# A change to a kernel

A Trainium2 kernel in raw Bass. Each change is traced through the code before it is run; then its result is given, and at the end why.

## The inputs

From the reference program:

~~~python
D_MODEL = 1024
BATCH = 1
SEQ = 256
DEPTH = 2
CHUNK = 64
Q_BLOCK = 128
ROPE_THETA = 10000.0
NORM_EPS = 1e-6
N_EVEN = (DEPTH + 1) // 2
N_ODD = DEPTH // 2
A_HEADS = D_MODEL // 128
A_HEAD_DIM = 64
A_LEFT_CHUNKS = 8
A_BAND = (A_LEFT_CHUNKS + 1) * CHUNK
A_MAX_REL = 256
A_WIDTH = A_HEADS * A_HEAD_DIM
B_HEADS = D_MODEL // 128
B_NOPE_DIM = 64
B_ROPE_DIM = 32
B_V_DIM = 64
B_Q_LORA = D_MODEL // 4
B_KV_LORA = D_MODEL // 8
B_WIDTH = B_HEADS * B_V_DIM
EVEN_IN = 3 * A_WIDTH + B_Q_LORA + B_KV_LORA + B_ROPE_DIM
EVEN_MIX = A_WIDTH + B_WIDTH
C_HEAD_DIM = 64
C_HEADS = D_MODEL // (2 * C_HEAD_DIM)
C_WIDTH = C_HEADS * 2 * C_HEAD_DIM
FF_DENSE = 2816
N_EXPERTS = 8
TOP_K = 2
FF_EXPERT = 3584
kernel_name = "hybrid_chunk_causal_relpos_mla_diffattn_moe"
_drawn_inputs = setup_inputs
def setup_inputs(seed: int = 0) -> dict:
    key = jax.random.key(seed)
    ks = iter(jax.random.split(key, 32))
    f32 = jnp.float32
    def w(shape, fan_in):
        return jax.random.normal(next(ks), shape, f32) * (fan_in ** -0.5)
    def gain(shape):
        return 1.0 + 0.02 * jax.random.normal(next(ks), shape, f32)
    x = jax.random.normal(next(ks), (BATCH, SEQ, D_MODEL), f32)
    offset = jax.random.randint(next(ks), (BATCH, 1), 0, 16, dtype=jnp.int32) * CHUNK
    positions = (offset + jnp.arange(SEQ, dtype=jnp.int32)[None, :]).astype(jnp.int32)
    return {
        "x": x,
        "positions": positions,
        "mix_norm_g": gain((DEPTH, D_MODEL)),
        "ffn_norm_g": gain((DEPTH, D_MODEL)),
        "w_in_even": w((N_EVEN, D_MODEL, EVEN_IN), D_MODEL),
        "rel_bias_a": 0.5 * jax.random.normal(next(ks), (N_EVEN, A_HEADS, 2 * A_MAX_REL + 1), f32),
        "q_norm_b": gain((N_EVEN, B_Q_LORA)),
        "w_uq_b": w((N_EVEN, B_Q_LORA, B_HEADS * (B_NOPE_DIM + B_ROPE_DIM)), B_Q_LORA),
        "kv_norm_b": gain((N_EVEN, B_KV_LORA)),
        "w_ukv_b": w((N_EVEN, B_KV_LORA, B_HEADS * (B_NOPE_DIM + B_V_DIM)), B_KV_LORA),
        "w_out_even": w((N_EVEN, EVEN_MIX, D_MODEL), EVEN_MIX),
        "w_in_odd": w((N_ODD, D_MODEL, 3 * C_WIDTH), D_MODEL),
        "lambda_q1": 0.1 * jax.random.normal(next(ks), (N_ODD, C_HEAD_DIM), f32),
        "lambda_k1": 0.1 * jax.random.normal(next(ks), (N_ODD, C_HEAD_DIM), f32),
        "lambda_q2": 0.1 * jax.random.normal(next(ks), (N_ODD, C_HEAD_DIM), f32),
        "lambda_k2": 0.1 * jax.random.normal(next(ks), (N_ODD, C_HEAD_DIM), f32),
        "subln_g": gain((N_ODD, 2 * C_HEAD_DIM)),
        "w_out_odd": w((N_ODD, C_WIDTH, D_MODEL), C_WIDTH),
        "w_gu_dense": w((N_EVEN, D_MODEL, 2 * FF_DENSE), D_MODEL),
        "w_down_dense": w((N_EVEN, FF_DENSE, D_MODEL), FF_DENSE),
        "w_router": w((N_ODD, D_MODEL, N_EXPERTS), D_MODEL),
        "w_gu_moe": w((N_ODD, N_EXPERTS, D_MODEL, 2 * FF_EXPERT), D_MODEL),
        "w_down_moe": w((N_ODD, N_EXPERTS, FF_EXPERT, D_MODEL), FF_EXPERT),
        "final_norm_g": gain((D_MODEL,)),
    }
def setup_inputs(seed=0):
    import zlib
    import numpy as np
    out = dict(_drawn_inputs(seed))
    spreads = {}
    factors = {'q_norm_b': 6.061, 'lambda_q2': 8.0, 'subln_g': 2.889, 'final_norm_g': 2.889}
    for name, (base, spread) in spreads.items():
        noise = np.random.default_rng([zlib.crc32(name.encode()), seed]).standard_normal(out[name].shape)
        drawn = base * np.exp(spread * noise) if base else spread * noise
        out[name] = __import__('jax').numpy.asarray(drawn.astype(out[name].dtype))
    for name, factor in factors.items():
        out[name] = (out[name] * factor).astype(out[name].dtype)
    return out
~~~

## The kernel

This version passes the check below. Parts that the changes do not touch are left out, as marked.

~~~python
import concourse.bass as bass
from concourse import mybir
from contextlib import ExitStack
import numpy as np
P = 128
D = 1024
S = 256
TT = S // P
KB = D // P
EVEN_IN = 1952
A_HEADS, A_DH, A_REL = 8, 64, 513
B_HEADS, B_NOPE, B_ROPE, B_V = 8, 64, 32, 64
# ... lines 13 to 16 left out
N_EXP, FF_EXP = 8, 3584
EPS = 1e-6
NEG = -1.0e30
A_SCALE = A_DH ** -0.5
B_SCALE = B_QK ** -0.5
C_SCALE = C_DH ** -0.5
LAMBDA_INIT = 0.8 - 0.6 * float(np.exp(-0.3))
# ... lines 24 to 31 stand in the diff
T_FFN = 14
N_FULL = FF_DENSE // CH
T_IN1 = T_FFN + 6 * N_FULL + 3
T_OUT1 = T_IN1 + 12
T_MOE = T_OUT1 + 4
M_CH = FF_EXP // CH
M_TILES = 6 * M_CH
IN0_ORDER = [3, 0, 1, 2]
TWO_PI = 2 * float(np.pi)
# ... lines 41 to 43 left out
def build(nc, a):
    F, R, I32 = mybir.dt.float32, mybir.dt.float32r, mybir.dt.int32
    ALU, ACT, AX = mybir.AluOpType, mybir.ActivationFunctionType, mybir.AxisListType
# ... lines 47 to 58 left out
    with ctx:
        def sb(name, shape, dt=F, where=ctx):
            return where.enter_context(nc.sbuf_tensor(name, shape, dt))
# ... lines 62 to 64 left out
        whi = [sb(f"whi{i}", [P, 2048], R) for i in range(SPLIT)]
        wlo = [sb(f"wlo{i}", [P, 2048], R) for i in range(SPLIT)]
        h = sb("h", [P, TT, D])
        gain_rows = sb("gain_rows", [4 * KB, P])
        gT = sb("gT", [P, 4 * KB])
        ident_r = sb("ident_r", [P, P], R)
        mask_r = sb("mask_r", [P, 64], R)
        consts = sb("consts_sb", [P, C_COLS])
        small_g = sb("small_g", [P, B_QL + B_KVL + C_DV])
        lam_in = sb("lam_in", [P, 4, C_DH])
        xn = sb("xn", [P, TT, D])
# ... lines 76 to 82 left out
        ms = sb("ms", [P, 32])
        rstd = sb("rstd", [P, 32])
        lam = sb("lam", [P, 8])
        mx = sb("mx", [P, 24, 4])
        nmx = sb("nmx", [P, 24, 4])
# ... lines 88 to 95 stand in the diff
        iota = consts[:, C_IOTA:C_IOTA + P]
# ... lines 97 to 102 stand in the diff
            xhi = sb("xhi", [P, KB, S], R, reuse)
            xlo = sb("xlo", [P, KB, S], R, reuse)
        with ExitStack() as reuse:
            qT = sb("qT", [P, KB, S], F, reuse)
            kT = sb("kT", [P, KB, S], F, reuse)
        hold = ctx.enter_context(nc.sbuf_tensor("hold_x", [P, 2 * KB * S], F))
        with ExitStack() as reuse:
# ... lines 110 to 113 left out
            qA = [sb(f"qA{i}", [P, 4, S], R, reuse) for i in range(2)]
            kA = [sb(f"kA{i}", [P, 4, S], R, reuse) for i in range(2)]
            bias = sb("bias", [P, A_HEADS, S], F, reuse)
            with ExitStack() as again:
                lat = sb("lat", [P, TT, B_QL + B_KVL], F, again)
                lhi = sb("lhi", [P, 3, S], R, again)
                llo = sb("llo", [P, 3, S], R, again)
# ... lines 121 to 130 left out
        with ExitStack() as reuse:
            vC = sb("vC", [P, TT, D], F, reuse)
            rotated = sb("rotated", [P, TT, D], F, reuse)
            qC = [sb(f"qC{i}", [P, KB, S], R, reuse) for i in range(2)]
            kC = [sb(f"kC{i}", [P, KB, S], R, reuse) for i in range(2)]
# ... lines 136 to 142 left out
        with ExitStack() as reuse:
            gain = [sb(f"gain{i}", [P, D], F, reuse) for i in range(2)]
            thi = sb("thi", [P, TT, D], R, reuse)
            tlo = sb("tlo", [P, TT, D], R, reuse)
            xghi = sb("xghi", [P, KB, P], R, reuse)
            xglo = sb("xglo", [P, KB, P], R, reuse)
            act_e = sb("act_e", [P, CH], F, reuse)
            hid_e = sb("hid_e", [P, CH], F, reuse)
            hehi = sb("hehi", [P, 4, P], R, reuse)
            helo = sb("helo", [P, 4, P], R, reuse)
            yhi = sb("yhi", [P, D], R, reuse)
            ylo = sb("ylo", [P, D], R, reuse)
            sel = sb("sel", [P, TT, P], R, reuse)
            selT = sb("selT", [P, S], R, reuse)
# ... lines 157 to 163 stand in the diff
            chosen = sb("chosen", [P, TT, 12], F, reuse)
            slot = sb("slot", [P, TT, 12], F, reuse)
            gate = sb("gate", [P, TT, 12], F, reuse)
            order = sb("order", [P, 16], F, reuse)
            order_i = sb("order_i", [P, 16], I32, reuse)
        ps = ctx.enter_context(nc.psum_tensor("ps", [P, 8, CH], F))
# ... lines 170 to 179 left out
        s_hiT, s_loT = sem("left_hi_ready"), sem("left_lo_ready")
# ... lines 181 to 192 left out
        s_logT, s_logS = sem("logitsT_full"), sem("logitsT_ready")
        s_wr, s_log, s_dlt, s_ex, s_cho, s_rank, s_order = [sem(n) for n in (
            "router_split", "logits_full", "second_minus_first", "second_exp", "choice_ready", "ranks_full", "passes_ready")]
        s_tok, s_tlo = sem("tokens_hi"), sem("tokens_split")
# ... lines 197 to 202 left out
        s_fin, s_out = sem("final_normed"), sem("stored")
        use, uses, fulls = {}, [0] * 8, [0] * 8
        def plan(key, bank, counted=True):
            use[key] = (bank, fulls[bank], uses[bank])
            fulls[bank] += 1
# ... lines 208 to 214 stand in the diff
        def plan_heads(name, groups):
            for g in range(groups):
                plan((name, g), 4 + g % 2)
        UNITS0, UNITS = A_HEADS + B_HEADS, A_HEADS + B_HEADS + C_HEADS
        plan_left(0)
        plan_columns("in0", 3, 0)
        plan_columns("in0", 0, 1)
        plan("lat0", 4, counted=False)
        plan("lat1", 5, counted=False)
# ... lines 224 to 265 left out
        LEFT = {0: 4, 1: 10, 2: 14, 3: 18, 5: 22}
# ... lines 267 to 273 left out
        def _(sp):
# ... lines 275 to 343 left out
            sp.wait_ge(s_order, 1)
# ... lines 345 to 349 left out
            for t in range(TT):
                sp.dma_start(a["out"][0, t * P:(t + 1) * P, :], xn[:, t, :]).then_inc(s_out, 16)
            sp.wait_ge(s_out, 16 * TT)
        @block.scalar
        def _(act):
            done = [0]
            act.dma_start(consts[:], a["consts"]).then_inc(s_consts, 16)
# ... lines 357 to 363 left out
            with nc.allow_non_contiguous_dma(reason="256 positions, the router's short rows"):
                act.dma_start(pos_i[:], a["positions"].rearrange("a (t p) -> p (a t)", p=P)).then_inc(s_pos, 16)
                act.dma_start(wr[:], a["w_router"][0].rearrange("(k p) n -> p k n", p=P)).then_inc(s_wr_in, 16)
            def split(n):
# ... lines 368 to 371 left out
                nc.scalar.activation(whi[n % SPLIT][:, 0:w], raw[n % RAW][:, 0:w], ACT.Copy).then_inc(s_hi, 1)
            def upto(n):
                while done[0] <= n:
                    split(done[0])
                    done[0] += 1
# ... lines 377 to 380 left out
            def left_hi(stage, groups=range(4)):
                for g in groups:
                    wait_full(act, ("left", stage, g))
# ... lines 384 to 390 left out
                    nc.scalar.activation(xhi[:, 2 * g:2 * g + 2, :], bank(("left", stage, g)).rearrange(
                        "p (k s) -> p k s", k=2), ACT.Copy).then_inc(s_hiT, 1)
# ... lines 393 to 397 left out
            def heads_hi(name, dst, groups):
                for g in range(groups):
                    wait_full(act, (name, g))
                    nc.scalar.activation(dst[:, 2 * g:2 * g + 2, :].rearrange("p k s -> p (k s)"), bank((name, g)),
                                         ACT.Copy).then_inc(s_qkhi, 1)
            act.wait_ge(s_consts, 16)
            nc.scalar.activation(ident_r[:], ident, ACT.Copy)
            nc.scalar.activation(mask_r[:], mask, ACT.Copy).then_inc(s_fr, 1)
# ... lines 406 to 434 left out
            nc.scalar.activation(lhi[:, 0:2, :], bank("lat0").rearrange("p (k s) -> p k s", k=2), ACT.Copy).then_inc(s_hiT, 1)
            wait_full(act, "lat1")
            nc.scalar.activation(lhi[:, 2, :], bank("lat1")[:, 0:S], ACT.Copy).then_inc(s_hiT, 1)
# ... lines 438 to 484 left out
            def probs_out(u, dst):
# ... lines 486 to 488 left out
                nc.scalar.activation(dst[u % 2][:, :], ps[:, 4 + u % 2, 0:384], ACT.Copy).then_inc(s_pT, 1)
            def left1_hi(groups):
                for g in groups:
                    act.wait_ge(s_mix, 4 * g + 4)
                    nc.scalar.activation(xhi[:, 2 * g:2 * g + 2, :].rearrange("p k s -> p (k s)"),
                                         xn[:, g // 2, g % 2 * CH:(g % 2 + 1) * CH], ACT.Copy).then_inc(s_hiT, 1)
# ... lines 495 to 510 left out
            def hid_hi(j, k=4):
                act.wait_ge(f_t, j + 1)
                nc.scalar.activation(hidhi[:, 0:k, :], ps[:, 4:6, :].rearrange("p b (k s) -> p (b k) s", k=2)[:, 0:k, :],
                                     ACT.Copy).then_inc(f_hhi, 1)
# ... lines 515 to 518 left out
            with act.Fori(1, N_FULL) as j:
                def split_next(r):
# ... lines 521 to 523 left out
                    nc.scalar.activation(whi[n % SPLIT][:, :], raw[n % RAW][:, :], ACT.Copy).then_inc(s_hi, 1)
# ... lines 525 to 538 left out
            upto(T_LAST + 5)
            hid_hi(LAST, 2)
            upto(T_LAST + 6)
            left_hi(3)
            squares(MIX1)
# ... lines 544 to 550 stand in the diff
            act.wait_ge(s_used, T_IN1 + 10)
            act.wait_ge(s_rstd, RSTD[MIX1])
            for t in range(TT):
                copy_out(("in1", 4, t), vC[:, t, 0:CH], scale=scale_of(MIX1, t))
            heads_hi("kC", kC[0], 4)
# ... lines 556 to 559 left out
            upto(T_OUT1 + 2)
            exponentials(UNITS0)
            for i in range(C_HEADS + 1):
# ... lines 563 to 567 left out
                if i:
# ... lines 569 to 572 left out
                    for t in range(TT):
                        col = SUBLN + C_HEADS * t + hd
                        last = nc.scalar.activation(junk[:, t, :], xn[:, t, hd * C_DV:(hd + 1) * C_DV], ACT.Square,
                                                    accum_out=ssq[:, col:col + 1])
                    last.then_inc(s_sqc, 1)
                if i >= 4:
                    nc.scalar.activation(xhi[:, i - 4, :], ps[:, 6 + (u - 1) % 2, S:2 * S], ACT.Copy).then_inc(c_hi, 1)
            for i, n in enumerate((2, 1)):
                act.wait_ge(c_t, i + 1)
                nc.scalar.activation(xhi[:, C_HEADS - 3 + 2 * i:C_HEADS - 3 + 2 * i + n, :].rearrange("p k s -> p (k s)"),
# ... lines 583 to 595 stand in the diff
                act.wait_ge(m_x, p + 1)
                nc.scalar.activation(xghi[:], ps[:, 6:8, :].rearrange("p b (k s) -> p (b k) s", k=4),
                                     ACT.Copy).then_inc(m_xhi, 1)
            def output_hi(p):
                act.wait_ge(m_auxr, p + 1)
                act.wait_ge(s_used, p * M_TILES + (T_MOE + M_TILES))
                nc.scalar.activation(yhi[:], ps[:, 3:5, :].rearrange("p b n -> p (b n)"), ACT.Copy,
                                     scale=gslot[:, 0:1]).then_inc(m_yhi, 1)
            def expert_pass(p, first):
                def split_tile(i, turns=0):
                    n = T_MOE + i
                    act.wait_ge(s_raw[n % RAW], p * (16 * M_CH) + turns * 16 + raw_count(n))
                    act.wait_ge(s_used, p * M_TILES + turns * 6 + (n - SPLIT + 1))
                    nc.scalar.activation(whi[n % SPLIT][:, :], raw[n % RAW][:, :], ACT.Copy).then_inc(s_hi, 1)
                def silu_e():
                    nc.scalar.activation(act_e[:], ps[:, 0, :], ACT.Silu).then_inc(m_act, 1)
                def hid_hi_e(j):
                    act.wait_ge(m_t, p * M_CH + j + 1)
                    nc.scalar.activation(hehi[:], ps[:, 2, :].rearrange("p (k s) -> p k s", k=4),
                                         ACT.Copy).then_inc(m_thi, 1)
# ... lines 616 to 620 left out
                act.wait_ge(s_used, p * M_TILES + (T_MOE + 2))
# ... lines 622 to 624 left out
                with act.Fori(1, M_CH) as j:
                    split_tile(6, turns=j - 1)
                    split_tile(7, turns=j - 1)
                    act.wait_ge(s_used, p * M_TILES + j * 6 + T_MOE)
# ... lines 629 to 637 left out
            act.wait_ge(s_order, 1)
# ... lines 639 to 645 left out
        def _(pool):
            steps = [0]
            def step(i):
                i.then_inc(s_pool, 1)
                steps[0] += 1
            def settle():
                pool.wait_ge(s_pool, steps[0])
# ... lines 653 to 662 left out
            pool.tensor_tensor(bias[0:64, :, 0:64], bias[0:64, :, 0:64],
                               spread(mask[0:64, :], [64, A_HEADS, 64], 1), ALU.add).then_inc(s_bias, 1)
# ... lines 665 to 688 left out
            for t in range(TT):
                x1, x2 = qB[:, t, :, 64:80], qB[:, t, :, 80:96]
                c, s = [spread(trig[:, i, t, 0:16], [P, B_HEADS, 16], 1) for i in (2, 3)]
                for i, (x, y) in enumerate(((x1, c), (x2, s), (x1, s), (x2, c))):
                    step(pool.tensor_tensor(ropeQ[:, i, :, :], x, y, ALU.mult))
                settle()
                pool.tensor_tensor(x1, ropeQ[:, 0, :, :], ropeQ[:, 1, :, :], ALU.subtract).then_inc(s_rope, 1)
                pool.tensor_tensor(x2, ropeQ[:, 2, :, :], ropeQ[:, 3, :, :], ALU.add).then_inc(s_rope, 1)
# ... lines 697 to 699 left out
            pool.wait_ge(s_rstd, 4)
            for table in (cc, ss):
                for t in range(TT):
                    pool.tensor_scalar(table[:, t, :], table[:, t, :], rstd[:, 2 * MIX1 + t:2 * MIX1 + t + 1], None,
                                       ALU.mult).then_inc(s_tab, 1)
# ... lines 705 to 710 stand in the diff
            done, steps = [0], [0]
            def step(i):
                i.then_inc(s_dve, 1)
                steps[0] += 1
            def settle():
                dve.wait_ge(s_dve, steps[0])
            def upto(n):
                while done[0] <= n:
                    m = done[0]
                    dve.wait_ge(s_hi, m + 1)
                    w = width_of(m)
                    dve.tensor_tensor(wlo[m % SPLIT][:, 0:w], raw[m % RAW][:, 0:w], whi[m % SPLIT][:, 0:w].bitcast(F),
                                      ALU.subtract).then_inc(s_lo, 1)
                    done[0] += 1
            def mean(c0, n, width, stride=1):
                cols = slice(c0, c0 + (n - 1) * stride + 1, stride)
                return dve.tensor_scalar(ms[:, cols], ssq[:, cols],
                                         1.0 / width, EPS, ALU.mult, ALU.add)
# ... lines 729 to 731 left out
            def norm(k, gains, done_sem):
                dve.wait_ge(s_rstd, RSTD[k])
                dve.wait_ge(s_gain[gains], 16)
                for t in range(TT):
                    dve.scalar_tensor_tensor(xn[:, t, :], h[:, t, :], rstd[:, 2 * k + t:2 * k + t + 1], gain[gains][:, :],
                                             ALU.mult, ALU.mult).then_inc(done_sem, 1)
            def left_lo(stage, groups=range(4)):
                for g in groups:
                    dve.wait_ge(s_hiT, LEFT[stage] - 3 + g)
                    key = ("left", stage, g)
                    if stage in GAIN:
# ... lines 743 to 746 left out
                        last.then_inc(s_loT, 1)
                        continue
                    dve.tensor_tensor(xlo[:, 2 * g:2 * g + 2, :], bank(key).rearrange("p (k s) -> p k s", k=2),
                                      xhi[:, 2 * g:2 * g + 2, :].bitcast(F), ALU.subtract).then_inc(s_loT, 1)
            def heads_lo(name, dst, groups, first):
                for g in range(groups):
                    dve.wait_ge(s_qkhi, first + g + 1)
                    dve.tensor_tensor(dst[1][:, 2 * g:2 * g + 2, :].rearrange("p k s -> p (k s)"), bank((name, g)),
                                      dst[0][:, 2 * g:2 * g + 2, :].rearrange("p k s -> p (k s)").bitcast(F),
                                      ALU.subtract).then_inc(free[use[(name, g)][0]], 1)
            def add_columns(stage, c):
                for t in range(TT):
                    part = h[:, t, c * CH:(c + 1) * CH]
                    dve.tensor_tensor(part, part, bank((stage, c, t)), ALU.add).then_inc(s_res, 1)
            dve.wait_ge(s_gfull, 1)
            dve.tensor_copy(gT[:], ps[:, 0, 0:4 * KB]).then_inc(s_gT, 1)
# ... lines 763 to 786 left out
            dve.tensor_scalar(trig[:, 1, :, :], trig[:, 1, :, :], -1.0, TWO_PI / 4, ALU.mult, ALU.add).then_inc(s_trig, 1)
# ... lines 788 to 793 left out
            for t in range(TT):
                for i, (c0, c1) in enumerate(((0, B_QL), (B_QL, B_QL + B_KVL))):
                    col = LAT + 2 * t + i
                    dve.scalar_tensor_tensor(lat[:, t, c0:c1], proj[:, t, 1536 + c0:1536 + c1], rstd[:, col:col + 1],
                                             small_g[:, c0:c1], ALU.mult, ALU.mult).then_inc(s_lat, 1)
            upto(5)
            dve.wait_ge(s_hiT, 5)
            dve.tensor_tensor(llo[:, 0:2, :], bank("lat0").rearrange("p (k s) -> p k s", k=2), lhi[:, 0:2, :].bitcast(F),
                              ALU.subtract).then_inc(s_loT, 1)
            dve.wait_ge(s_hiT, 6)
            dve.tensor_tensor(llo[:, 2, :], bank("lat1")[:, 0:S], lhi[:, 2, :].bitcast(F), ALU.subtract).then_inc(s_loT, 1)
            step(dve.tensor_scalar(g_sub, g_sub, 1.0 - LAMBDA_INIT, None, ALU.mult))
            dve.wait_ge(s_lam_in, 64)
            for i in range(2):
                last = dve.tensor_tensor_reduce(out=lam_in[:, 2 * i, :], in0=lam_in[:, 2 * i, :], in1=lam_in[:, 2 * i + 1, :],
                                                scale=1.0, scalar=0.0, op0=ALU.mult, op1=ALU.add, accum_out=lam[:, i:i + 1])
            last.then_inc(s_lam, 1)
            upto(9)
            heads_lo("qA", qA, 2, 0)
            heads_lo("kA", kA, 2, 2)
            upto(11)
            for g in range(4):
                key = ("kB", g)
# ... lines 817 to 823 stand in the diff
                if u < A_HEADS:
                    if u >= 2:
                        dve.wait_ge(s_exp, u - 1)
                    for (c0, c1) in ((0, 128), (128, 384)):
                        n = c1 - c0
                        step(dve.scalar_tensor_tensor(biased[u % 2][:, c0:c1], ps[:, 2 * (u % 2), c0:c1], A_SCALE,
                                                      bias[:, u, n - 1::-1], ALU.mult, ALU.add))
                    settle()
                maps = 1 if u < UNITS0 else 2
                for m in range(maps):
                    for t, (c0, c1) in enumerate(((0, 128), (128, 384))):
                        col = 2 * m + t
                        src = biased[u % 2][:, c0:c1] if u < A_HEADS else ps[:, 2 * (u % 2) + m, c0:c1]
                        step(dve.reduce_max(mx[:, u, col:col + 1], src, AX.X))
                settle()
                scale = 1.0 if u < A_HEADS else B_SCALE if u < UNITS0 else C_SCALE
                dve.tensor_scalar(nmx[:, u, 0:2 * maps], mx[:, u, 0:2 * maps], -scale, None, ALU.mult).then_inc(s_nm, 1)
            def over_sum(u):
                dve.wait_ge(s_exp, u + 1)
                step(dve.reciprocal(rden[:, u, 0:2], den[:, u, 0:2]))
                settle()
                for t, (c0, c1) in enumerate(((0, 128), (128, 384))):
                    last = dve.tensor_scalar(probs[u % 2][:, c0:c1], probs[u % 2][:, c0:c1], rden[:, u, t:t + 1], None, ALU.mult)
                last.then_inc(s_prn, 1)
            def left1_lo(groups):
                for g in groups:
                    dve.wait_ge(s_hiT, LEFT[1] - 3 + g)
                    dve.tensor_tensor(xlo[:, 2 * g:2 * g + 2, :].rearrange("p k s -> p (k s)"),
                                      xn[:, g // 2, g % 2 * CH:(g % 2 + 1) * CH],
                                      xhi[:, 2 * g:2 * g + 2, :].rearrange("p k s -> p (k s)").bitcast(F),
                                      ALU.subtract).then_inc(s_loT, 1)
# ... lines 855 to 860 stand in the diff
                if u + 2 < UNITS0:
                    maxima(u + 2)
                if u == UNITS0 - 1:
                    left1_lo((0, 1, 2))
                dve.wait_ge(s_of, u + 1)
                rows, at = slice(64 * (u % 2), 64 * (u % 2) + 64), u // 2 % 4 * S
                dve.tensor_copy(xn[rows, u // 8, at:at + S], ps[rows, 6 + u % 2, 0:S]).then_inc(s_mix, 1)
# ... lines 868 to 877 left out
            def hidden(j, width=CH):
                dve.wait_ge(f_act, j + 1)
                for t in range(TT):
                    last = dve.scalar_tensor_tensor(hid[:, t, 0:width], ps[:, 2 + t, 0:width],
                                                    rstd[:, 2 * FFN0 + t:2 * FFN0 + t + 1], act_g[:, t, 0:width],
                                                    ALU.mult, ALU.mult)
                last.then_inc(f_h, 1)
            def hid_lo(j, k=4):
                dve.wait_ge(f_hhi, j + 1)
                dve.tensor_tensor(hidlo[:, 0:k, :], ps[:, 4:6, :].rearrange("p b (k s) -> p (b k) s", k=2)[:, 0:k, :],
                                  hidhi[:, 0:k, :].bitcast(F), ALU.subtract).then_inc(f_ht, 1)
            def add_down(t, half):
                part = h[:, t, half * CH:(half + 1) * CH]
                dve.tensor_tensor(part, part, ps[:, 6 + t, :], ALU.add).then_inc(f_add, 1)
# ... lines 892 to 894 left out
            with dve.Fori(1, N_FULL) as j:
                def split_next(r):
                    n = T_FFN + 4 + r
                    dve.wait_ge(s_hi, (j - 1) * 6 + (n + 1))
                    dve.tensor_tensor(wlo[n % SPLIT][:, :], raw[n % RAW][:, :], whi[n % SPLIT][:, :].bitcast(F),
                                      ALU.subtract).then_inc(s_lo, 1)
# ... lines 901 to 941 left out
            for c in range(4):
# ... lines 943 to 947 left out
                for t in range(TT):
# ... lines 949 to 951 left out
                    step(dve.tensor_tensor(r0, x, spread(cc[:, t, :], [P, 8, C_DH], 1), ALU.mult))
                    step(dve.tensor_tensor(r1[:, :, 0:32], x[:, :, 32:64], spread(ss[:, t, 0:32], [P, 8, 32], 1), ALU.mult))
                    dve.tensor_tensor(r1[:, :, 32:64], x[:, :, 0:32], spread(ss[:, t, 32:64], [P, 8, 32], 1),
                                      ALU.mult).then_inc(free[use[key][0]], 1)
                    settle()
                    wait_free(dve, key)
                    dve.tensor_tensor(rotated[:, t, c % 2 * CH:(c % 2 + 1) * CH], rot[0][:, :], rot[1][:, :],
                                      ALU.add).then_inc(s_rot, 1)
# ... lines 960 to 966 stand in the diff
            step(dve.tensor_scalar(lam[:, 5:6], lam[:, 4:5], LAMBDA_INIT, None, ALU.add))
# ... lines 968 to 974 stand in the diff
                settle()
                if u >= UNITS0 + 2:
                    dve.wait_ge(s_ptf, u - 1)
                for t, (c0, c1) in enumerate(((0, 128), (128, 384))):
                    step(dve.tensor_scalar(scaled2[:, c0:c1], probs1[u % 2][:, 1, c0:c1], rden[:, u, 2 + t:3 + t],
                                           lam[:, 5:6], ALU.mult, ALU.mult))
                settle()
                for t, (c0, c1) in enumerate(((0, 128), (128, 384))):
                    last = dve.scalar_tensor_tensor(diff[u % 2][:, c0:c1], probs1[u % 2][:, 0, c0:c1], rden[:, u, t:t + 1],
                                                    scaled2[:, c0:c1], ALU.mult, ALU.subtract)
                last.then_inc(s_diff, 1)
                dve.wait_ge(s_diff, u - UNITS0 + 1)
# ... lines 987 to 992 stand in the diff
                    difference(u + 1)
                if u + 2 < UNITS:
                    maxima(u + 2)
                if 0 <= i - 2 < C_HEADS:
                    hd = i - 2
                    dve.wait_ge(s_rstd, RSTD[MIX1] + 1 + hd)
                    for t in range(TT):
                        head = xn[:, t, hd * C_DV:(hd + 1) * C_DV]
                        col = SUBLN + C_HEADS * t + hd
                        last = dve.scalar_tensor_tensor(head, head, rstd[:, col:col + 1], g_sub, ALU.mult, ALU.mult)
                    last.then_inc(s_sub, 1)
                if u < UNITS:
                    dve.wait_ge(s_of, u + 1)
                    dve.tensor_copy(xn[:, :, i * C_DV:(i + 1) * C_DV],
# ... lines 1007 to 1010 left out
                if 0 <= i - 4 < C_HEADS - 3:
                    dve.wait_ge(c_hi, i - 3)
                    dve.tensor_tensor(xlo[:, i - 4, :], ps[:, 6 + (u - 1) % 2, S:2 * S], xhi[:, i - 4, :].bitcast(F),
                                      ALU.subtract).then_inc(c_lo, 1)
            for i, n in enumerate((2, 1)):
                dve.wait_ge(c_hi, C_HEADS - 2 + i)
                blocks = slice(C_HEADS - 3 + 2 * i, C_HEADS - 3 + 2 * i + n)
                dve.tensor_tensor(xlo[:, blocks, :].rearrange("p k s -> p (k s)"), ps[:, 4 + i, 0:n * S],
                                  xhi[:, blocks, :].rearrange("p k s -> p (k s)").bitcast(F), ALU.subtract).then_inc(c_lo, 1)
            upto(T_OUT1 + 3)
            dve.wait_ge(s_used, T_OUT1 + 2)
# ... lines 1022 to 1041 stand in the diff
                                       ALU.mult))
            settle()
            src = logit
            for i in range(2):
                step(dve.reduce_max(rs[:, 2 * i, :], src[:] if i == 0 else rt[:, 0, :, :], AX.X))
                settle()
                step(dve.tensor_tensor(rt[:, 1, :, :], src[:] if i == 0 else rt[:, 0, :, :], grid(rs[:, 2 * i, :]), ALU.is_equal))
                settle()
                step(dve.tensor_tensor(rt[:, 1, :, :], rt[:, 1, :, :], over_tiles(r8), ALU.mult))
                settle()
                step(dve.reduce_max(rs[:, 2 * i + 1, :], rt[:, 1, :, :], AX.X))
                settle()
                step(dve.tensor_tensor(rt[:, 2 + i, :, :], rt[:, 1, :, :], grid(rs[:, 2 * i + 1, :]), ALU.is_equal))
                settle()
                if i == 0:
                    step(dve.scalar_tensor_tensor(rt[:, 0, :, :], rt[:, 2, :, :], -3.0e38, logit[:], ALU.mult, ALU.add))
                    settle()
            dve.tensor_tensor(rs[:, 4, :], rs[:, 2, :], rs[:, 0, :], ALU.subtract).then_inc(s_dlt, 1)
            dve.tensor_tensor(chosen[:, :, 0:8], rt[:, 2, :, :], rt[:, 3, :, :], ALU.add).then_inc(s_cho, 1)
            dve.wait_ge(s_ex, 1)
            step(dve.tensor_scalar(rs[:, 6, :], rs[:, 5, :], 1.0, None, ALU.add))
            settle()
            step(dve.reciprocal(rs[:, 7, :], rs[:, 6, :]))
            settle()
            step(dve.tensor_tensor(rs[:, 8, :], rs[:, 5, :], rs[:, 7, :], ALU.mult))
            settle()
            step(dve.tensor_tensor(rt[:, 4, :, :], rt[:, 2, :, :], grid(rs[:, 7, :]), ALU.mult))
            step(dve.tensor_tensor(rt[:, 5, :, :], rt[:, 3, :, :], grid(rs[:, 8, :]), ALU.mult))
            settle()
            step(dve.tensor_tensor(gate[:, :, 0:8], rt[:, 4, :, :], rt[:, 5, :, :], ALU.add))
            def select(p):
                dve.tensor_copy(gcur[:], gate[:, :, ds(p, 1)].rearrange("p t o -> p (t o)"))
                for t in range(TT):
# ... lines 1075 to 1111 stand in the diff
                                  ALU.subtract).then_inc(m_xlo, 1)
            def output_lo(p):
                dve.wait_ge(m_yhi, p + 1)
                dve.wait_ge(m_auxr, p + 1)
                dve.scalar_tensor_tensor(ylo[:], ps[:, 3:5, :].rearrange("p b n -> p (b n)"), gslot[:, 0:1],
                                         yhi[:].bitcast(F), ALU.mult, ALU.subtract).then_inc(m_ylo, 1)
            def add_back(p, t):
                for half in range(2):
                    dve.wait_ge(m_acc, p * 4 + (2 * t + half + 1))
                    part = h[:, t, half * CH:(half + 1) * CH]
                    dve.tensor_tensor(part, part, ps[:, 6 + half, :], ALU.add).then_inc(m_add, 1)
            def expert_pass(p, first):
                def split_tile(i, turns=0):
                    n = T_MOE + i
                    dve.wait_ge(s_hi, p * M_TILES + turns * 6 + (n + 1))
                    dve.tensor_tensor(wlo[n % SPLIT][:, :], raw[n % RAW][:, :], whi[n % SPLIT][:, :].bitcast(F),
                                      ALU.subtract).then_inc(s_lo, 1)
                def hidden_e(j):
                    dve.wait_ge(m_act, p * M_CH + j + 1)
                    dve.tensor_tensor(hid_e[:], act_e[:], ps[:, 1, :], ALU.mult).then_inc(m_h, 1)
                def hid_lo_e(j):
                    dve.wait_ge(m_thi, p * M_CH + j + 1)
                    dve.tensor_tensor(helo[:], ps[:, 2, :].rearrange("p (k s) -> p k s", k=4), hehi[:].bitcast(F),
                                      ALU.subtract).then_inc(m_tr, 1)
# ... lines 1136 to 1144 left out
                dve.wait_ge(s_used, p * M_TILES + (T_MOE + 4))
# ... lines 1146 to 1152 left out
                with dve.Fori(1, M_CH) as j:
# ... lines 1154 to 1157 left out
                    split_tile(9, j - 1)
                    dve.wait_ge(s_used, p * M_TILES + j * 6 + (T_MOE + 2))
                    hidden_e(j)
                    split_tile(10, j - 1)
                    split_tile(11, j - 1)
# ... lines 1163 to 1169 stand in the diff
            output_lo(passes - 1)
            for i in range(4):
                dve.wait_ge(last_acc, i + 1)
                part = h[:, i // 2, i % 2 * CH:(i % 2 + 1) * CH]
                dve.tensor_tensor(part, part, ps[:, 6 + i % 2, :], ALU.add).then_inc(last_add, 1)
# ... lines 1175 to 1177 left out
        def _(pe):
            def three(out, left, right, start, stop):
                for i, (l, r) in enumerate(((0, 0), (0, 1), (1, 0))):
                    last = pe.matmul(out, left[l], right[r], start=start and i == 0, stop=stop and i == 2)
                return last
# ... lines 1183 to 1187 left out
            def halves(stage):
                return s_loT, LEFT[stage] - 2, LEFT[stage]
            def all_read(counts):
                for b, n in enumerate(counts):
                    if n:
                        pe.wait_ge(free[b], n)
            def transposes(key, blocks):
                acquire(key)
                for i, src in enumerate(blocks):
                    m = src.shape[1]
                    last = pe.transpose(ps[0:m, use[key][0], i * P:(i + 1) * P], src, ident)
                last.then_inc(full[use[key][0]], 1)
            def left_operand(stage, src, source=None, counts=()):
# ... lines 1201 to 1209 stand in the diff
                    last.then_inc(full[use[key][0]], 1)
            def columns(stage, c, n, width=CH, left=None, between=None):
                for t in range(TT):
                    acquire((stage, c, t))
                for b in range(2):
                    if b and between:
                        between()
                    if left:
                        pe.wait_ge(left[0], left[1 + b])
                    pe.wait_ge(s_lo, n + b + 1)
                    w = tile(n + b, 4, width)
                    for t in range(TT):
                        for k in range(4):
                            kb = 4 * b + k
                            last = three(bank((stage, c, t))[:, 0:width],
                                         [x[:, kb, t * P:(t + 1) * P] for x in (xhi, xlo)],
                                         [x[:, k, :] for x in w], kb == 0, kb == KB - 1)
# ... lines 1227 to 1229 left out
            pe.transpose(ps[:, 0, 0:4 * KB], gain_rows[:, :], ident[0:4 * KB, 0:4 * KB]).then_inc(s_gfull, 1)
# ... lines 1231 to 1239 left out
            pe.wait_ge(s_loT, 6)
# ... lines 1241 to 1355 left out
            for r in range(4):
                if r < 2:
                    pe.wait_ge(s_loT, LEFT[2] - 2 + 2 * r)
# ... lines 1359 to 1410 left out
            for c in range(6):
                columns("in1", c, T_IN1 + 2 * c, left=None if c else halves(3))
# ... lines 1413 to 1428 left out
                headT(C_HEADS - 2, 4, S).then_inc(c_t, 1)
                headT(C_HEADS - 1, 5, 0).then_inc(c_t, 1)
            for c in range(2):
                if c == 0:
                    columns("out1", c, T_OUT1, left=(c_lo, C_HEADS // 2, C_HEADS - 1), between=last_heads)
# ... lines 1434 to 1448 stand in the diff
            pe.matmul(ps[:, 1, 8:16], ones, chosen[:, 0, 0:8], start=True, stop=False)
            pe.matmul(ps[:, 1, 8:16], tri, chosen[:, 1, 0:8], start=False, stop=True)
            pe.matmul(ps[:, 1, 16:24], ones, chosen[:, 0, 0:8], start=True, stop=False)
            pe.matmul(ps[:, 1, 16:24], ones, chosen[:, 1, 0:8], start=False, stop=True).then_inc(s_rank, 1)
            def gather(p):
                pe.wait_ge(m_sel, p + 1)
                for k in range(KB):
                    for t in range(TT):
                        for i, x in enumerate((thi, tlo)):
# ... lines 1458 to 1460 left out
            def scatter(p, t):
                for half in range(2):
                    if t:
                        pe.wait_ge(m_add, p * 4 + (half + 1))
                    for n, y in enumerate((yhi, ylo)):
# ... lines 1466 to 1468 left out
            def expert_pass(p, first):
                def ready(i, turns=0):
                    pe.wait_ge(s_lo, p * M_TILES + turns * 6 + (T_MOE + i + 1))
# ... lines 1472 to 1524 left out
            pe.wait_ge(s_tlo, TT)
            gather(0)
            expert_pass(0, True)
            pe.wait_ge(s_order, 1)
# ... lines 1529 to 1532 left out
            for i in range(4):
                if i >= 2:
                    pe.wait_ge(last_add, i - 1)
                for n, y in enumerate((yhi, ylo)):
# ... lines 1537 to 1542 left out
def constants():
    c = np.zeros((P, C_COLS), np.float32)
    c[:, C_ID:C_ID + P] = np.eye(P)
    c[:, C_TRI:C_TRI + P] = np.triu(np.ones((P, P)), 1)
    c[:, C_ONES:C_ONES + P] = 1.0
    c[:, C_IOTA:C_IOTA + P] = np.arange(P)
    c[0:64, C_MASK:C_MASK + 64] = NEG
    at = C_FREQ
    for dim in (B_ROPE, C_DH):
        power = np.power(np.float32(10000.0), np.arange(0, dim, 2, dtype=np.float32) / np.float32(dim))
        c[:, at:at + dim // 2] = np.float32(1.0) / power
# ... lines 1554 to 1559 stand in the diff
    from concourse.bass_utils import run_bass_kernel_spmd
    nc = bacc.Bacc("TRN2", target_bir_lowering=False, num_devices=1)
    arrays, aps = {}, {}
    for name in _INS:
        arrays[name] = np.ascontiguousarray(inputs[name])
    arrays["consts"] = constants()
# ... lines 1566 to 1571 left out
~~~

## The check

Each version is built for the chip and then run in the instruction-level simulator with its race detector on. The run must end, and the outputs must be finite and agree with the reference within bounds. A version can fail by a data race, a semaphore race, a deadlock, NaN or inf, wrong values, a read of memory that it has not written, or a refusal by the build. The simulator fills memory that was never written with NaN and refuses most reads of bytes that still belong to an earlier tile. The race detector takes semaphore waits and drains, with what follows from them, as order. Queue order serves between TensorE's matmuls and transposes, except in the row-tile case below; on another engine it does not order a compute instruction's write after an earlier compute instruction's read, whatever the distance. It also counts as data races, when nothing orders them, two engines on one PSUM bank and 32-partition quadrant, reads included; two matmuls from different row tiles of one tiling mode into one bank and quadrant; and two Pool instructions in which different Q7 cores both read or both write the same 16 partitions, the cores being counted from each operand's start partition. A wait on an engine's compute instruction covers its earlier compute instructions. Most reads of SBUF or PSUM bytes last written under another tensor's name are refused, padding included.

## Change 1, to the kernel above

~~~diff
--- before.py
+++ after.py
@@ -24,8 +24,8 @@
 CH = 512
 MAX_PASS = N_EXP + 3
 C_ID, C_TRI, C_ONES, C_IOTA = 0, 128, 256, 384
-C_MASK, C_FREQ, C_E8, C_R8 = 512, 576, 624, 632
-C_COLS = 640
+C_MASK, C_FREQ, C_E8, C_R8, C_FOLD = 512, 576, 624, 632, 640
+C_COLS = 648
 N_FREQ = 48
 RAW, SPLIT = 6, 3
 T_IN0, T_UQ, T_UKV, T_IN0V, T_OUT0 = 0, 6, 7, 8, 10
@@ -88,8 +88,7 @@
         den = sb("den", [P, 24, 4])
         rden = sb("rden", [P, 24, 4])
         wr = sb("wr", [P, KB, N_EXP])
-        wrhi = sb("wrhi", [P, KB, N_EXP], R)
-        wrlo = sb("wrlo", [P, KB, N_EXP], R)
+        wr2 = sb("wr2", [P, KB, 2 * N_EXP], R)
         ident = consts[:, C_ID:C_ID + P]
         tri = consts[:, C_TRI:C_TRI + P]
         ones = consts[:, C_ONES:C_ONES + P]
@@ -97,6 +96,7 @@
         mask = consts[:, C_MASK:C_MASK + 64]
         e8 = consts[:, C_E8:C_E8 + 8]
         r8 = consts[:, C_R8:C_R8 + 8]
+        fold = consts[0:2 * N_EXP, C_FOLD:C_FOLD + 8]
         gq, gkv = small_g[:, 0:B_QL], small_g[:, B_QL:B_QL + B_KVL]
         g_sub = small_g[:, B_QL + B_KVL:]
         with ExitStack() as reuse:
@@ -157,7 +157,7 @@
             gcur = sb("gcur", [P, TT], F, reuse)
             gslot = sb("gslot", [P, 1], F, reuse)
             logit = sb("logit", [P, TT, 8], F, reuse)
-            logT = sb("logT", [N_EXP, S], F, reuse)
+            logT = sb("logT", [2 * N_EXP, S], F, reuse)
             rt = sb("rt", [P, 16, TT, 8], F, reuse)
             rs = sb("rs", [P, 16, TT], F, reuse)
             scan = sb("scan", [P, 4, 16], F, reuse)
@@ -208,7 +208,7 @@
             uses[bank] += counted
         def plan_left(stage):
             for g in range(4):
-                plan(("left", stage, g), 4 + g % 2, counted=False)
+                plan(("left", stage, g), 4 + g, counted=False)
         def plan_columns(stage, c, pair):
             for t in range(TT):
                 plan((stage, c, t), 2 * pair + t, counted=stage[:3] != "out")
@@ -544,7 +544,7 @@
             act.wait_ge(s_lam, 1)
             nc.scalar.activation(lam[:, 2:4], lam[:, 0:2], ACT.Exp).then_inc(s_lam, 1)
             act.wait_ge(s_wr_in, 16)
-            nc.scalar.activation(wrhi[:], wr[:], ACT.Copy).then_inc(s_wr, 1)
+            nc.scalar.activation(wr2[:, :, 0:N_EXP], wr[:], ACT.Copy).then_inc(s_wr, 1)
             upto(T_IN1 + 7)
             heads_hi("qC", qC[0], 4)
             upto(T_IN1 + 11)
@@ -583,13 +583,13 @@
                                      ps[:, 4 + i, 0:n * S], ACT.Copy).then_inc(c_hi, 1)
             act.dma_start(gain[0][:], a["ffn_norm_g"][1:2, :].to_broadcast([P, D])).then_inc(s_gain[0], 16)
             act.dma_start(gain[1][:], a["final_norm_g"].rearrange("(a n) -> a n", a=1).to_broadcast([P, D])).then_inc(s_gain[1], 16)
-            upto(T_MOE)
             left_hi(5)
             squares(FFN1)
-            upto(T_MOE + 2)
+            upto(T_MOE)
             for t in range(TT):
                 act.wait_ge(s_xn, t + 1)
                 nc.scalar.activation(thi[:, t, :], xn[:, t, :], ACT.Copy).then_inc(s_tok, 1)
+            upto(T_MOE + 2)
             act.wait_ge(s_dlt, 1)
             nc.scalar.activation(rs[:, 5, :], rs[:, 4, :], ACT.Exp).then_inc(s_ex, 1)
             def gathered_hi(p):
@@ -705,6 +705,9 @@
             for hd in range(C_HEADS):
                 rsqrt(5 + hd, SUBLN + hd, TT, C_HEADS)
             rsqrt(5 + C_HEADS, 2 * FFN1, 2)
+            for t in range(TT):
+                pool.wait_ge(s_tok, t + 1)
+                pool.tensor_tensor(tlo[:, t, :], xn[:, t, :], thi[:, t, :].bitcast(F), ALU.subtract).then_inc(s_tlo, 1)
             rsqrt(6 + C_HEADS, 2 * FINAL, 2)
         @block.vector
         def _(dve):
@@ -817,7 +820,6 @@
                 wait_full(dve, key)
                 dve.tensor_copy(kT[0:B_QK, 2 * g:2 * g + 2, :].rearrange("p k s -> p (k s)"),
                                 ps[0:B_QK, use[key][0], :]).then_inc(free[use[key][0]], 1)
-            upto(12)
             dve.wait_ge(s_bias, 1)
             def maxima(u):
                 dve.wait_ge(s_sc, u + 1)
@@ -855,6 +857,7 @@
             maxima(0)
             maxima(1)
             over_sum(0)
+            upto(12)
             for u in range(UNITS0):
                 if u + 1 < UNITS0:
                     over_sum(u + 1)
@@ -960,7 +963,7 @@
                     dve.wait_ge(s_rot, 2 * c + t + 1)
                 if c == 1:
                     dve.wait_ge(s_wr, 1)
-                    dve.tensor_tensor(wrlo[:], wr[:], wrhi[:].bitcast(F), ALU.subtract).then_inc(s_wr, 1)
+                    dve.tensor_tensor(wr2[:, :, N_EXP:], wr[:], wr2[:, :, 0:N_EXP].bitcast(F), ALU.subtract).then_inc(s_wr, 1)
             dve.wait_ge(s_lam, 2)
             step(dve.tensor_tensor(lam[:, 4:5], lam[:, 2:3], lam[:, 3:4], ALU.subtract))
             settle()
@@ -968,7 +971,6 @@
             settle()
             upto(T_IN1 + 11)
             heads_lo("kC", kC, 4, 8)
-            upto(T_OUT1 + 2)
             def difference(u):
                 dve.wait_ge(s_exp, u + 1)
                 step(dve.reciprocal(rden[:, u, :], den[:, u, :]))
@@ -987,6 +989,7 @@
             maxima(UNITS0)
             maxima(UNITS0 + 1)
             difference(UNITS0)
+            upto(T_OUT1 + 2)
             for i in range(C_HEADS + 2):
                 u = UNITS0 + i
                 if u + 1 < UNITS:
@@ -1022,20 +1025,15 @@
             add_columns("out1", 0)
             dve.wait_ge(s_used, T_OUT1 + 4)
             add_columns("out1", 1)
-            upto(T_MOE)
             left_lo(5)
             rstd_of(FFN1)
-            upto(T_MOE + 2)
             norm(FFN1, 0, s_xn)
-            for t in range(TT):
-                dve.wait_ge(s_tok, t + 1)
-                dve.tensor_tensor(tlo[:, t, :], xn[:, t, :], thi[:, t, :].bitcast(F), ALU.subtract).then_inc(s_tlo, 1)
             def grid(x):
                 return spread(x, [P, TT, 8], 2)
             def over_tiles(x):
                 return spread(x, [P, TT, 8], 1)
             dve.wait_ge(s_logT, 1)
-            dve.tensor_copy(logT[:], ps[0:N_EXP, 0, 0:S]).then_inc(s_logS, 1)
+            dve.tensor_copy(logT[:], ps[0:2 * N_EXP, 0, 0:S]).then_inc(s_logS, 1)
             dve.wait_ge(s_log, 1)
             for t in range(TT):
                 step(dve.tensor_scalar(logit[:, t, :], ps[:, 0, S + 8 * t:S + 8 * t + 8], rstd[:, 2 * FFN1 + t:2 * FFN1 + t + 1], None,
@@ -1075,37 +1073,11 @@
                     last = dve.tensor_scalar(sel[:, t, :], iota, slot[:, t, ds(p, 1)], chosen[:, t, ds(p, 1)],
                                              ALU.is_equal, ALU.mult)
                 last.then_inc(m_sel, 1)
-            step(dve.memset(scan[:], 0.0))
-            for table in (chosen, slot, gate):
-                step(dve.memset(table[:, :, MAX_PASS:], 0.0))
             dve.wait_ge(s_rank, 1)
             step(dve.tensor_copy(slot[:, :, 0:8], ps[:, 1, 0:16].rearrange("p (t e) -> p t e", t=TT)))
             settle()
             select(0)
-            step(dve.tensor_scalar(scan[:, 0, 8:16], ps[:, 1, 16:24], float(P), None, ALU.is_gt))
-            settle()
-            for i, shift in enumerate((1, 2, 4)):
-                step(dve.tensor_tensor(scan[:, i + 1, 8:16], scan[:, i, 8:16], scan[:, i, 8 - shift:16 - shift], ALU.add))
-                settle()
-            step(dve.tensor_copy(order[:, 0:8], e8))
-            step(dve.memset(order[:, 11:15], 0.0))
-            step(dve.tensor_scalar(order[:, 15:16], scan[:, 3, 15:16], float(N_EXP), None, ALU.add))
-            for q in range(MAX_PASS - N_EXP):
-                step(dve.scalar_tensor_tensor(rt[:, 6, 0, :], scan[:, 3, 8:16], q + 1.0, scan[:, 0, 8:16], ALU.is_equal, ALU.mult))
-                settle()
-                step(dve.tensor_tensor(rt[:, 6, 1, :], rt[:, 6, 0, :], e8, ALU.mult))
-                for i, table in enumerate((chosen, slot, gate)):
-                    step(dve.tensor_tensor(rt[:, 7 + i, :, :], table[:, :, 0:8], over_tiles(rt[:, 6, 0, :]), ALU.mult))
-                settle()
-                step(dve.reduce_sum(order[:, 8 + q:9 + q], rt[:, 6, 1, :], AX.X))
-                step(dve.reduce_sum(chosen[:, :, 8 + q], rt[:, 7, :, :], AX.X))
-                step(dve.reduce_sum(rs[:, 9, :], rt[:, 8, :, :], AX.X))
-                step(dve.reduce_sum(gate[:, :, 8 + q], rt[:, 9, :, :], AX.X))
-                settle()
-                step(dve.tensor_scalar(slot[:, :, 8 + q], rs[:, 9, :], -float(P), None, ALU.add))
-            settle()
-            dve.tensor_copy(order_i[:], order[:]).then_inc(s_order, 1)
-            dve.wait_ge(s_order, 1)
+            upto(T_MOE + 2)
             def gathered_lo(p):
                 dve.wait_ge(m_xhi, p + 1)
                 dve.tensor_tensor(xglo[:], ps[:, 6:8, :].rearrange("p b (k s) -> p (b k) s", k=4), xghi[:].bitcast(F),
@@ -1163,7 +1135,34 @@
                 hid_lo_e(M_CH - 1)
                 gathered_lo(p + 1)
             gathered_lo(0)
+            step(dve.memset(scan[:], 0.0))
+            for table in (chosen, slot, gate):
+                step(dve.memset(table[:, :, MAX_PASS:], 0.0))
+            step(dve.tensor_scalar(scan[:, 0, 8:16], ps[:, 1, 16:24], float(P), None, ALU.is_gt))
+            settle()
+            for i, shift in enumerate((1, 2, 4)):
+                step(dve.tensor_tensor(scan[:, i + 1, 8:16], scan[:, i, 8:16], scan[:, i, 8 - shift:16 - shift], ALU.add))
+                settle()
+            step(dve.tensor_copy(order[:, 0:8], e8))
+            step(dve.memset(order[:, 11:15], 0.0))
+            step(dve.tensor_scalar(order[:, 15:16], scan[:, 3, 15:16], float(N_EXP), None, ALU.add))
+            for q in range(MAX_PASS - N_EXP):
+                step(dve.scalar_tensor_tensor(rt[:, 6, 0, :], scan[:, 3, 8:16], q + 1.0, scan[:, 0, 8:16], ALU.is_equal, ALU.mult))
+                settle()
+                step(dve.tensor_tensor(rt[:, 6, 1, :], rt[:, 6, 0, :], e8, ALU.mult))
+                for i, table in enumerate((chosen, slot, gate)):
+                    step(dve.tensor_tensor(rt[:, 7 + i, :, :], table[:, :, 0:8], over_tiles(rt[:, 6, 0, :]), ALU.mult))
+                settle()
+                step(dve.reduce_sum(order[:, 8 + q:9 + q], rt[:, 6, 1, :], AX.X))
+                step(dve.reduce_sum(chosen[:, :, 8 + q], rt[:, 7, :, :], AX.X))
+                step(dve.reduce_sum(rs[:, 9, :], rt[:, 8, :, :], AX.X))
+                step(dve.reduce_sum(gate[:, :, 8 + q], rt[:, 9, :, :], AX.X))
+                settle()
+                step(dve.tensor_scalar(slot[:, :, 8 + q], rs[:, 9, :], -float(P), None, ALU.add))
+            settle()
+            dve.tensor_copy(order_i[:], order[:]).then_inc(s_order, 1)
             expert_pass(0, True)
+            dve.wait_ge(s_order, 1)
             passes = dve.value_load(order_i[0:1, 15:16], min_val=N_EXP, max_val=MAX_PASS)
             with dve.Fori(1, passes) as p:
                 expert_pass(p, False)
@@ -1201,9 +1200,6 @@
                 for g in range(4):
                     if g % 2 == 0 and counts:
                         pe.wait_ge(source, counts[g // 2])
-                    prior = LEFT[stage] - 4 + g - 2
-                    if g >= 2:
-                        pe.wait_ge(s_loT, prior + 1)
                     key = ("left", stage, g)
                     for i, (k, t) in enumerate(((2 * g, 0), (2 * g, 1), (2 * g + 1, 0), (2 * g + 1, 1))):
                         last = pe.transpose(ps[:, use[key][0], i * P:(i + 1) * P], src[:, t, k * P:(k + 1) * P], ident)
@@ -1434,15 +1430,17 @@
                 else:
                     columns("out1", c, T_OUT1 + 2)
             left_operand(5, h, s_res, (6, 8))
-            pe.wait_ge(s_loT, LEFT[5])
             pe.wait_ge(s_wr, 2)
             for k in range(KB):
-                last = three(ps[0:N_EXP, 0, 0:S], [wrhi[:, k, :], wrlo[:, k, :]], [x[:, k, :] for x in (xhi, xlo)],
-                             k == 0, k == KB - 1)
+                if k % 2 == 0:
+                    pe.wait_ge(s_loT, LEFT[5] - 3 + k // 2)
+                for i, x in enumerate((xhi, xlo)):
+                    last = pe.matmul(ps[0:2 * N_EXP, 0, 0:S], wr2[:, k, :], x[:, k, :], start=k == 0 and i == 0,
+                                     stop=k == KB - 1 and i == 1)
             last.then_inc(s_logT, 1)
             pe.wait_ge(s_logS, 1)
             for t in range(TT):
-                last = pe.transpose(ps[:, 0, S + 8 * t:S + 8 * t + 8], logT[:, t * P:(t + 1) * P], ident[0:N_EXP, 0:N_EXP])
+                last = pe.matmul(ps[:, 0, S + 8 * t:S + 8 * t + 8], logT[:, t * P:(t + 1) * P], fold, start=True, stop=True)
             last.then_inc(s_log, 1)
             pe.wait_ge(s_cho, 1)
             pe.matmul(ps[:, 1, 0:8], tri, chosen[:, 0, 0:8], start=True, stop=True)
@@ -1554,6 +1552,7 @@
         at += dim // 2
     c[:, C_E8:C_E8 + 8] = np.arange(8)
     c[:, C_R8:C_R8 + 8] = 8 - np.arange(8)
+    c[0:2 * N_EXP, C_FOLD:C_FOLD + 8] = np.concatenate([np.eye(N_EXP), np.eye(N_EXP)])
     return c
 def kernel(**inputs):
     import concourse.bacc as bacc
~~~

### Trace

1. The diff, hunk by hunk.
 - Constants: C_FOLD = 640, C_COLS = 648, a [16, 8] `fold` view.
 - `wrhi`/`wrlo` become `wr2` [P, 8, 16]; `logT` grows to 16 partitions.
 - `plan_left`: banks 4, 5, 6, 7 instead of 4, 5, 4, 5. `left_operand` loses its `s_loT` wait for g >= 2.
 - ACT: `wr2` low half; `upto(T_MOE)` moves behind `left_hi(5)` and `squares(FFN1)`; `upto(T_MOE + 2)` moves behind the `thi` copies.
 - Pool takes over the `tlo` subtraction and `s_tlo`.
 - DVE: `upto(12)`, `upto(T_OUT1 + 2)` and `upto(T_MOE + 2)` move later; `upto(T_MOE)` goes; the scan/order block moves from before `gathered_lo(0)` to after it; the `s_order` wait moves after `expert_pass(0, True)`.
 - PE: router in two matmuls per k, waiting on `s_loT` by group; `fold` matmul in place of the transpose.
 - `constants()`: two stacked identities.

2. `wr2`. ACT writes columns 0:8 and raises `s_wr` to 1. DVE waits 1, reads them, writes 8:16 and raises it to 2. PE has `pe.wait_ge(s_wr, 2)` before the first read. All 16 columns are written under the name `wr2`. ACT's increment is ordered before DVE's, so 2 has one meaning.

3. Router arithmetic. For each k, `wr2[:, k, :]` is [128, 16] against [128, 256], giving [16, 256] in bank 0. Rows 0-7 hold whi·(xhi+xlo), rows 8-15 wlo·(xhi+xlo). `start` is true only at k=0, i=0 and `stop` only at k=7, i=1. `logT` [16, 128] as stationary operand with `fold` [16, 8] gives [128, 8], row e plus row e+8. The old three products are all present, with lo·lo added. Does the second `start=True` in bank 0 harm t=0? The Trainium skill's PSUM page says that it clears bits and not data, and each group is one matmul. The values stand.

4. Router waits. LEFT[5]=22, so k=0 waits 19, k=2 waits 20, k=4 waits 21, k=6 waits 22: groups g=0..3, two k each. Each `left_lo` increment follows a wait on `s_hiT`, which covers `xhi`. Bank 0's out1 readers, `add_columns`, precede `left_lo(5)` on DVE, so 19 covers them.

5. Banks 6 and 7 for left stages. Within a stage each group now owns a bank, so the deleted wait guarded nothing that remains. At stage 5, earlier readers are the head reads at `S:2S` and the `xn` copies. out1 waits `c_lo` to 7 = 5 + 2, which covers all of them. The next writer is `gather(0)`, after `s_loT` 22. For stage 3, in1 has `halves(3)`; for stage 2, r=1 waits LEFT[2]. The length of the `full` list is in a left-out line and is not guessed at.

6. Pool's `tlo`. It waits `s_tok` t+1, which ACT raises after waiting `s_xn`, so both `xn` and `thi` are ready. The operands are SBUF, as Pool needs. The final norm's overwrite of `xn` waits for a later Pool increment, from `rsqrt(6 + C_HEADS, ...)`. PE waits `s_tlo` TT before `gather(0)`. That access is ordered.

7. ACT's moved `upto(T_MOE)`. PE needs tile T_OUT1+3 before it can finish out1 and reach `left_operand(5, ...)`. Printed ACT calls are `upto(T_OUT1 + 2)` and then, formerly, `upto(T_MOE)` ahead of `left_hi(5)`. If no call in the left-out lines 563-567 or 569-572 splits T_OUT1+3, then ACT waits in `left_hi(5)` for PE, PE waits for `s_lo` T_OUT1+4, and DVE waits for `s_hi` T_OUT1+4: a cycle. Those loop lines are left out, so the question stays open and is a real second suspect.

8. DVE's moved splits. `upto(T_MOE + 2)` now stands before `gathered_lo(0)`. ACT makes those halves before `act.wait_ge(s_dlt, 1)`, from `s_used` up to T_OUT1+4, which out1 supplies. DVE's wait is met. `upto(12)` and `upto(T_OUT1 + 2)` come only later and still precede the printed uses.

9. The moved scan block. Its memsets write columns 11: of `chosen`, and its sums write columns 8-10; PE's rank matmuls read 0:8. `s_order` is raised before `expert_pass(0, True)` on DVE, and the wait stands before `value_load`, so the register load is ordered. SP, PE and ACT wait `s_order` 1 as before. `expert_pass(0, True)` does not print a use of the extra columns.

10. The block also reads PSUM: `scan[:, 0, 8:16], ps[:, 1, 16:24]`. Formerly DVE executed this before `gathered_lo(0)`, whose `m_xlo` increment covered it. Now `gathered_lo(0)` raises `m_xlo` first, then come four memsets, then the read of bank 1. What does PE write to bank 1 next? The expert pass puts the gate product in bank 0 (`ACT.Silu` on `ps[:, 0, :]`) and the up product in bank 1 (`act_e[:], ps[:, 1, :]`).

11. Which wait could hold PE back? ACT reads bank 0 after `s_used` T_MOE+2 and DVE reads bank 1 after T_MOE+4, so tiles 0,1 feed the gate and 2,3 the up product. Tile 2 needs `s_lo` >= T_MOE+3. DVE supplied that in `upto(T_MOE + 2)`, before `gathered_lo(0)`. `m_xlo` 1 is also earlier than the scan. Tile 3's split comes after the scan, but bank 1 is already written by tile 2. PE's own expert lines 1472-1524 are left out; the printed consumer waits fix the tile order.

12. Could distance save it? PE has tiles 0 and 1 to do first, so the read may come earlier in time. The detector counts semaphores and drains, and no increment lies between the scan read and PE's first bank 1 write. The PSUM page also names a TensorE write against a VectorE read in one bank × quadrant a collision. The pair is DVE read `ps[:, 1, 16:24]` against PE's up matmul over all 512 columns of bank 1.

13. Weighing. The router, the left banks and Pool's `tlo` close. The unordered bank 1 read follows from printed lines on every schedule. The possible cycle at tile T_OUT1+3 would be met earlier, but hangs on unseen loop lines. The forecast is a data race on PSUM bank 1, with a hang as the next likeliest outcome.

Verdict before the run: it fails with a data race (chance of passing: 10 in 100).

### Result

The version deadlocked.

~~~text
DeadlockException: Deadlock detected!
simulate(): machine quiescent with 68 timeline(s) still parked — deadlock:
  core 0 I-1318: parked on SemWait { wait: SyncWait { sync_type: semaphore, id: 139, ant_name: Some("mean_ready"), wait_mode: sem_ge_imm, wait_value: Some(13), wait_reg: None }, receive_overhead_ns: 35 }
  core 0 I-2112: parked on SemWait { wait: SyncWait { sync_type: semaphore, id: 119, ant_name: Some("hi_ready"), wait_mode: sem_ge_imm, wait_value: Some(63), wait_reg: None }, receive_overhead_ns: 7 }
[cut]
~~~

## Trying a fix

Step 7 found it: `hi_ready` 63 is tile T_OUT1+3 = 62, DVE's `upto(T_OUT1 + 3)`; `mean_ready` 13 is likely Pool's FFN1 `rsqrt`, downstream. ACT must split 62 before `left_hi(5)`. Steps 10-12's bank 1 race, and the unsettled `scan` memset, are mended too. The message is cut.

~~~diff
--- before.py
+++ after.py
@@ -584,4 +584,5 @@
             act.dma_start(gain[0][:], a["ffn_norm_g"][1:2, :].to_broadcast([P, D])).then_inc(s_gain[0], 16)
             act.dma_start(gain[1][:], a["final_norm_g"].rearrange("(a n) -> a n", a=1).to_broadcast([P, D])).then_inc(s_gain[1], 16)
+            upto(T_OUT1 + 3)
             left_hi(5)
             squares(FFN1)
@@ -1074,8 +1075,10 @@
                                              ALU.is_equal, ALU.mult)
                 last.then_inc(m_sel, 1)
+            step(dve.memset(scan[:], 0.0))
             dve.wait_ge(s_rank, 1)
             step(dve.tensor_copy(slot[:, :, 0:8], ps[:, 1, 0:16].rearrange("p (t e) -> p t e", t=TT)))
             settle()
             select(0)
+            step(dve.tensor_scalar(scan[:, 0, 8:16], ps[:, 1, 16:24], float(P), None, ALU.is_gt))
             upto(T_MOE + 2)
             def gathered_lo(p):
@@ -1136,8 +1139,6 @@
                 gathered_lo(p + 1)
             gathered_lo(0)
-            step(dve.memset(scan[:], 0.0))
             for table in (chosen, slot, gate):
                 step(dve.memset(table[:, :, MAX_PASS:], 0.0))
-            step(dve.tensor_scalar(scan[:, 0, 8:16], ps[:, 1, 16:24], float(P), None, ALU.is_gt))
             settle()
             for i, shift in enumerate((1, 2, 4)):
~~~

Tile 62 now gets its high half before ACT needs the new transposes, so the cycle is open. The bank 1 read precedes the `s_lo` increments of tiles T_MOE to T_MOE+2, which PE's up product needs, and the settle after the `slot` copy covers the `scan` memset. No count changes, since `step` keeps its own. The remaining risk is a fault after the old stop, in the left-out expert lines or in Pool's `tlo`. Chance of passing: 82 in 100.

The patched version passed the check.

The run confirms that the added `upto(T_OUT1 + 3)` opens the cycle; that the version holds on a chip was not tested. It cures the fault: `upto(T_MOE)` stays late. Of the moved block only the `scan` memset and the bank 1 read return to earlier places; the rest of it stays moved. Those hunks had no run of their own, and PE's wait for the tiles' `s_lo` rests on left-out expert lines.

## Why change 1 failed

The deciding rule comes from the code: an engine runs its own stream in order, so an increment placed after a wait cannot release that wait. Before the change `upto(T_MOE)` stood ahead of `left_hi(5)` on ACT and made tile 62 on its way to 63. Tile 63 may stay later. A chip would hang too, since these are real semaphore waits in the program.

The trace in hindsight. Step 7 found this very cycle and then left it open on the chance of another `upto` in the ACT loop; step 13 ranked it below a PSUM race that the program never reaches. The printed evidence favoured the hang: `upto(T_OUT1 + 2)` stands before the loop, and the next printed split was the moved `upto(T_MOE)`. Step 8 repeats the slip, taking for granted that "out1 supplies" T_OUT1+4.

Step 12 says no increment lies between the scan read and PE's write. The read itself carries `step`'s increment, and tile 3's split raises `s_lo`; what is missing is an increment that a printed PE wait before tile 2 uses. Step 13's claim that the unordered read follows from printed lines "on every schedule" is false as well: PE's expert lines are left out, and no schedule of this version gets past the cycle. Step 10 lists the memsets ahead of that read but not the `settle()` that the move lost between the `scan` memset and the write to `scan[:, 0, 8:16]`.

The failing run tested neither, because the deadlock comes first.

To carry over. When a cumulative `upto(n)` moves past a blocking wait, list each tile that it alone produced, and check whether the producer of that wait needs one of them, directly or through another engine, here tile 62 through `s_hi` and `s_lo` 63.
